# A change to a kernel

A Trainium2 kernel in Tile. Each change is traced through the code before it is run; then its result is given, and at the end why.

## The inputs

From the reference program:

~~~python
D_MODEL = 1024
BATCH = 1
SEQ = 1024
DEPTH = 2
DEC_BATCH = 1
DEC_SEQ = 32
PAST_LEN = 512
CHUNK = 64
Q_BLOCK = 128
N_MIXERS = 2
N_SSD = (DEPTH + 1) // 2
N_SB = DEPTH // 2
SSD_EXPAND = 2
D_INNER = SSD_EXPAND * D_MODEL
SSD_HEADDIM = 64
SSD_HEADS = D_INNER // SSD_HEADDIM
SSD_GROUPS = 8
SSD_HPG = SSD_HEADS // SSD_GROUPS
SSD_STATE = 128
SSD_CONV = 4
CONV_DIM = D_INNER + 2 * SSD_GROUPS * SSD_STATE
D_IN_PROJ = 2 * D_INNER + 2 * SSD_GROUPS * SSD_STATE + SSD_HEADS
SB_HEADS = 16
SB_HEADDIM = D_MODEL // SB_HEADS
SB_SCALE = 1.0 / math.sqrt(SB_HEADDIM)
D_FF = 4 * D_MODEL
EPS = 1e-6
kernel_name = 'hybrid_ssd_stickbreaking_stream_step'
_first_inputs = setup_inputs
_narrow_inputs = setup_inputs
~~~

The reference program's inputs, by name, type and shape:

~~~text
x_prompt: float32 [1, 1024, 1024]
x_sample: float32 [1, 32, 1024]
state_ssm: float32 [1, 1, 32, 64, 128]
state_conv: float32 [1, 1, 3, 4096]
cache_k: float32 [1, 1, 512, 16, 64]
cache_v: float32 [1, 1, 512, 16, 64]
norm_mix: float32 [2, 1024]
norm_mlp: float32 [2, 1024]
ssd_in_w: float32 [1, 1024, 6176]
ssd_conv_w: float32 [1, 4, 4096]
ssd_conv_b: float32 [1, 4096]
ssd_dt_bias: float32 [1, 32]
ssd_a_log: float32 [1, 32]
ssd_d: float32 [1, 32]
ssd_norm_w: float32 [1, 2048]
ssd_out_w: float32 [1, 2048, 1024]
sb_qkv_w: float32 [1, 1024, 3072]
sb_q_gain: float32 [1, 64]
sb_k_gain: float32 [1, 64]
sb_out_w: float32 [1, 1024, 1024]
mlp_up: float32 [2, 1024, 4096]
mlp_down: float32 [2, 4096, 1024]
~~~

## The kernel

This version passes the check below. Parts that the changes do not touch are left out, as marked.

~~~python
from contextlib import ExitStack
import concourse.bass as bass
import concourse.tile as tile
from concourse import mybir
from concourse._compat import with_exitstack
F32 = mybir.dt.float32
F32R = mybir.dt.float32r
BF16 = mybir.dt.bfloat16
I32 = mybir.dt.int32
AF = mybir.ActivationFunctionType
ALU = mybir.AluOpType
PSUM = bass.MemoryType.PSUM
D = 1024
SEQ = 1024
DEC = 32
T = SEQ + DEC
KD = D // 128
NG = 3
GW = T // NG
QW = T // 4
GRP = [slice(g * GW, (g + 1) * GW) for g in range(NG)]
EPS = 1e-6
PAST = 512
C_ONES = 0
C_BLK = 128
C_ID = 256
C_MASK = 384
C_NMIX = 512
C_NMLP = C_NMIX + 16
C_CW = C_NMLP + 16
C_CB = C_CW + 128
C_SC = C_CB + 32
C_DTB = C_SC + 96
C_AL = C_DTB + 1
C_DS = C_AL + 1
C_NW = C_DS + 16
C_QG = C_NW + 16
C_KG = C_QG + 1
C_HALF = C_KG + 1
NC_COLS = C_HALF + 4
def weave(main, side, lead=0):
    n, m = len(main), len(side)
    j = 0
    for i, f in enumerate(main):
        f()
        want = max(i + 1 - lead, 0) * m // (n - lead)
        while j < want:
            side[j]()
            j += 1
    while j < m:
        side[j]()
        j += 1
def late(make, n):
    box = []
    def go(i):
        if i == 0:
            box.extend(make())
            assert len(box) == n, len(box)
        box[i]()
    return [lambda i=i: go(i) for i in range(n)]
@with_exitstack
def hybrid_step(ctx: ExitStack, tc: tile.TileContext, xt, cst, cbf, w_in, w_out, w_up0, w_dn0, w_qkv, w_o,
                w_up1, w_dn1, ssm0, ck, cv, y_o, pssm_o, sssm_o, conv_o, pk_o, v_o):
    nc = tc.nc
    ve, sc, gp, te = nc.vector, nc.scalar, nc.gpsimd, nc.tensor
    dma = nc.sync.dma_start
    cp = ctx.enter_context(tc.tile_pool(name="cp", bufs=1))
    ap = ctx.enter_context(tc.tile_pool(name="ap", bufs=1))
    wp = ctx.enter_context(tc.tile_pool(name="wp", bufs=1))
    hx = ctx.enter_context(tc.tile_pool(name="hx", bufs=1))
    dp = ctx.enter_context(tc.tile_pool(name="dp", bufs=1, space=bass.MemoryType.DRAM))
    cs = cp.tile([128, NC_COLS], F32, name="cs", tag="cs")
    cb16 = cp.tile([128, 320], BF16, name="cb16", tag="cb16")
# ... lines 74 to 76 left out
    def col(c, n=1):
        return cs[:, c:c + n]
    rstd = ap.tile([128, T], F32, name="rstd", tag="rstd")
    xg = {}
    rota = {"ws": [0, 1], "wh": [0, 1, 2], "wl": [0, 1, 2]}
    def wtile(kind, dt, name):
        n = rota[kind].pop(0)
        rota[kind].append(n)
        return wp.tile([128, 1024], dt, name=f"{kind}_{name}", tag=f"{kind}{n}")
    eng = [ve]
    def load_w(src, name):
        st = wtile("ws", F32, name)
        dma(st, src)
        return split_w(st, name)
    def split_w(st, name):
        hi = wtile("wh", F32R, name)
        lo = wtile("wl", F32R, name)
        sc.activation(hi, st, AF.Copy)
        eng[0].tensor_tensor(lo, st, hi.bitcast(F32), op=ALU.subtract)
        return hi, lo
    def gemm(src, xs, pp, evac, name, f0=0, w=None, tag="g", gmajor=False, mid=None, step=4):
        box = {}
        nk = len(xs)
        def start():
            box["w"] = w() if callable(w) else load_w(src, name)
            box["ps"] = [pp.tile([128, 512], F32, name=f"ps_{name}_{g}", tag=tag) for g in range(NG)]
        def kstep(k):
            if k == 0:
                start()
            wh, wl = box["w"]
            xh, xl = xs[k]
            c = k * (1024 // nk) + f0
            for i, (a, b) in enumerate(((wh, xh), (wh, xl), (wl, xh))):
                for g in range(NG):
                    te.matmul(box["ps"][g][:, :GW], a[:, c:c + 128], b[:, GRP[g]],
                              start=(k == 0 and i == 0), stop=(k == nk - 1 and i == 2))
            if k == nk - 1:
                if mid:
                    mid()
                for g in range(NG):
                    evac(g, box["ps"][g][:, :GW])
        def gstep(g, k0):
            if k0 == 0:
                if g == 0:
                    box["w"] = w() if callable(w) else load_w(src, name)
                box["ps"] = pp.tile([128, 512], F32, name=f"ps_{name}_{g}", tag=tag)
            wh, wl = box["w"]
            for k in range(k0, min(k0 + step, nk)):
                xh, xl = xs[k]
                c = k * (1024 // nk) + f0
                for i, (a, b) in enumerate(((wh, xh), (wh, xl), (wl, xh))):
                    te.matmul(box["ps"][:, :GW], a[:, c:c + 128], b[:, GRP[g]],
                              start=(k == 0 and i == 0), stop=(k == nk - 1 and i == 2))
            if k0 + step >= nk:
                evac(g, box["ps"][:, :GW])
        if gmajor:
            return [lambda g=g, k=k: gstep(g, k) for g in range(NG) for k in range(0, nk, step)]
        return [lambda k=k: kstep(k) for k in range(nk)]
    def run(thunks):
        for f in thunks:
            f()
    def xsplit(d, x, gain, name):
        h = ap.tile([128, T], F32R, name=f"xh_{name}", tag=f"xh{d}")
        l = ap.tile([128, T], F32R, name=f"xl_{name}", tag=f"xl{d}")
        if gain is None:
            sc.activation(h, x, AF.Copy)
            ve.tensor_tensor(l, x, h.bitcast(F32), op=ALU.subtract)
        else:
            sc.activation(h, x, AF.Copy, scale=gain)
            ve.scalar_tensor_tensor(l, x, gain, h.bitcast(F32), op0=ALU.mult, op1=ALU.subtract)
        xg[d] = (h, l)
    def rsqrt(m, y, t):
        ve.tensor_scalar(y.bitcast(I32), m.bitcast(I32), 1, None, op0=ALU.logical_shift_right)
        ve.tensor_scalar(y.bitcast(I32), y.bitcast(I32), -1, 0x5F3759DF, op0=ALU.mult, op1=ALU.add)
        for _ in range(3):
            ve.scalar_tensor_tensor(t, m, -0.5, y, op0=ALU.mult, op1=ALU.mult)
            ve.tensor_tensor(t, t, y, op=ALU.mult)
            ve.scalar_tensor_tensor(y, t, 1.5, y, op0=ALU.add, op1=ALU.mult)
    def colsum(pp, tag, lhs, x, name):
        ps = pp.tile([128, 512], F32, name=f"ss_{name}", tag=tag)
        for c in range(4):
            te.matmul(ps[32 * c:32 * c + 32, :QW], lhs, x[:, QW * c:QW * c + QW], start=True, stop=True)
        return ps[:, :QW]
    def spread(y, out, k, name):
        d = dp.tile([4, k, QW], F32, name=f"sd_{name}", tag=f"sd{k}", bufs=2)
        dma(d.rearrange("c h t -> (c h) t"), y[0:128:32 // k, :])
        n = 128 // k
        for h in range(k):
            dma(out[n * h:n * h + n].rearrange("p (c t) -> p c t", c=4), d[:, h, :].partition_broadcast(n))
    class Norm:
        def __init__(self, gain_col, tp, name, tag="sq", bufs=2):
            self.tp, self.name, self.gain, self.tag, self.bufs = tp, name, gain_col, tag, bufs
            self.n = 0
        def scratch(self, name):
            return self.tp.tile([128, T], F32, name=f"{name}_{self.name}", tag=self.tag, bufs=self.bufs)
        def add(self, d, x, sq=None, add=None):
            xsplit(d, x, col(self.gain + d), f"{self.name}{d}")
            if self.n == 0:
                self.acc = self.tp.tile([128, T], F32, name=f"acc_{self.name}", tag="acc", bufs=1)
            s = self.scratch(f"sq{d}") if self.n else self.acc
            if sq is gp:
                gp.tensor_tensor(s, x, x, op=ALU.mult)
            else:
                sc.activation(s, x, AF.Square)
            if self.n:
                (add or (ve if self.n == KD - 1 else gp)).tensor_tensor(self.acc, self.acc, s, op=ALU.add)
            self.n += 1
        def finish(self, pp, tag="g", square=False):
            ps = colsum(pp, tag, ones[:, :32], self.acc, self.name)
            m, y, t = (self.acc[:, QW * i:QW * i + QW] for i in range(3))
            ve.tensor_scalar(m, ps, 1.0 / D, EPS, op0=ALU.mult, op1=ALU.add)
            if square:
                ve.reciprocal(y, m)
            else:
                rsqrt(m, y, t)
            spread(y, rstd, 1, self.name)
    def ssd_layer():
        acs_d = dp.tile([32, T], F32, name="acs_d", tag="acs_d")
        een_d = dp.tile([32, 9], F32, name="een_d", tag="een_d")
        yn_d = dp.tile([16, 128, T], F32, name="yn_d", tag="yn_d")
        st = ExitStack()
        with st:
            sp = st.enter_context(tc.tile_pool(name="sp", bufs=1))
            qp = st.enter_context(tc.tile_pool(name="qp", bufs=2))
            first = ExitStack()
            pg = first.enter_context(tc.tile_pool(name="p0", bufs=6, space=PSUM))
            p1 = first.enter_context(tc.tile_pool(name="p1", bufs=2, space=PSUM))
            pa = None
            pre = [sp.tile([128, T + 6], F32, name=f"pre{i}", tag=f"pre{i}") for i in range(2)]
            for p in pre:
                ve.memset(p[:, 0:3], 0.0)
            w48 = load_w(w_in[48], "i48")
            nm = Norm(C_NMIX, qp, "n0", tag="cv")
            for d in range(KD):
                x = hx.tile([128, T], F32, name=f"x0_{d}", tag=f"h{d}")
                dma(x, xt[d])
                if d == 0:
                    dma(cs, cst)
                nm.add(d, x, gp if d % 2 else sc, ve)
            dma(cb16, cbf)
            SW = 288
            dtT = sp.tile([128, 9, 32], F32, name="dtT", tag="dtT")
            ddT = sp.tile([128, 9, 32], F32, name="ddT", tag="ddT")
            naT = sp.tile([128, 9, 32], F32, name="naT", tag="naT")
            een = sp.tile([128, 32, 9], F32, name="een", tag="een")
            def P32(n):
                return qp.tile([128, SW], F32, name=n, tag=n, bufs=1)
            v, dt, u, s, s2, q, acs, rs = (P32(n) for n in ("dtv", "dt", "dtu", "dts", "dts2", "dtq", "acs", "rs"))
            ve.memset(v[:, 256:SW], 0.0)
            def dt_evac(g, ps):
                t0, t1 = g * GW, (g + 1) * GW
                for sg in range(5):
                    lo, hi = max(256 * sg, t0), min(256 * sg + 256, t1, T)
                    if lo < hi:
                        p0, c0 = (32 * sg, lo - 256 * sg) if sg < 4 else (0, lo - 768)
                        ve.tensor_tensor(v[p0:p0 + 32, c0:c0 + hi - lo], ps[96:128, lo - t0:hi - t0],
                                         rstd[96:128, lo:hi], op=ALU.mult)
            def dt_chain():
                na = qp.tile([128, 1], F32, name="na", tag="na", bufs=1)
# ... lines 236 to 241 left out
                ve.tensor_tensor(s, s, u, op=ALU.mult)
                sc.activation(s2, s, AF.Square)
                ve.tensor_scalar(q, s2, 2.0 / 17, 2.0 / 15, op0=ALU.mult, op1=ALU.add)
                for c in (13, 11, 9, 7, 5, 3, 1):
# ... lines 246 to 249 left out
                ve.tensor_scalar(u, dt, na[:, 0:1], -1.0, op0=ALU.mult, op1=ALU.mult)
                gp.memset(rs, 1.0)
                for c in range(3):
                    gp.memset(rs[:, 128 * c:128 * c + 1], 0.0)
                ve.tensor_tensor_scan(acs, rs, u, 0.0, op0=ALU.mult, op1=ALU.add)
                ee = qp.tile([128, 3], F32, name="ee", tag="ee", bufs=1)
                for c in range(3):
# ... lines 257 to 270 left out
            def dt_tokens():
                for src, dst, scl, n in ((dt, dtT, 1.0, "dt"), (s, ddT, 1.0, "dd"), (acs, naT, -1.0, "na")):
                    ps = pg.tile([128, 512], F32, name=f"tp_{n}", tag="g")
                    for c in range(2):
                        te.transpose(ps[:, 128 * c:128 * c + 128], src[:, 128 * c:128 * c + 128], ident)
                    te.transpose(ps[0:32, 256:288], src[0:32, 256:SW], ident[0:32, 0:32])
                    sc.activation(dst[:, 0:8, :].rearrange("p (s c) h -> p c s h", c=2),
                                  ps[:, 0:256].rearrange("p (c s h) -> p c s h", c=2, h=32), AF.Copy, scale=scl)
                    sc.activation(dst[0:32, 8, :], ps[0:32, 256:288], AF.Copy, scale=scl)
            cwh = sp.tile([128, 160], F32, name="cwh", tag="cwh")
            sc.activation(cwh, cs[:, C_CW:C_CW + 160], AF.Copy, scale=0.5)
            cvo = sp.tile([128, 32, 6], F32, name="cvo", tag="cvo")
            slots = {}
            cnt = [0]
            def conv_tile(g, kind):
# ... lines 286 to 290 left out
                def evac(gi, ps):
                    lo, hi = gi * GW, (gi + 1) * GW
                    if hi <= SEQ:
                        ve.tensor_tensor(p[:, 3 + lo:3 + hi], ps, rstd[:, GRP[gi]], op=ALU.mult)
                    else:
                        n = SEQ - lo
                        ve.tensor_tensor(p[:, 3 + lo:3 + SEQ], ps[:, :n], rstd[:, lo:SEQ], op=ALU.mult)
                        ve.tensor_tensor(p[:, 6 + SEQ:], ps[:, n:], rstd[:, SEQ:], op=ALU.mult)
                        post()
                def post():
# ... lines 301 to 304 left out
                    a = qp.tile([128, T + 6], F32, name=f"cv_{g}{kind}", tag="cv", bufs=2)
# ... lines 306 to 309 left out
                    o = hx.tile([128, T], F32, name=f"s_{g}{kind}", tag=f"h{4 * (g % 2) + slot}")
# ... lines 311 to 316 left out
            def z_tile(g, j, gmajor=True):
                fi = 6 * g + 4 + j
                box = {}
                def slot():
                    if g == 7:
                        return hx.tile([128, T], F32, name=f"z_{g}{j}", tag=f"h{j}")
                    return qp.tile([128, T], F32, name=f"z_{g}{j}", tag=f"z{j}", bufs=1)
                def evac(gi, ps):
                    if gi == 0:
                        box["z"] = slot()
                    z = box["z"]
                    ve.scalar_tensor_tensor(z[:, GRP[gi]], ps, 0.5, rstd[:, GRP[gi]], op0=ALU.mult, op1=ALU.mult)
                    if gi == NG - 1:
                        t = qp.tile([128, T + 6], F32, name=f"zt_{g}{j}", tag="cv", bufs=2)
                        sc.activation(t[:, :T], z, AF.Tanh)
                        ve.scalar_tensor_tensor(z, t[:, :T], 1.0, z, op0=ALU.add, op1=ALU.mult)
                        slots[g, f"z{j}"] = z
                return gemm(w_in[fi], [xg[k] for k in range(KD)], pg, evac, f"i{fi}", gmajor=gmajor)
            def scan_thunks(g):
                out = []
                box = {}
                def stage_a(c):
# ... lines 339 to 341 left out
                    ab = qp.tile([128, 4, 128], F32, name=f"ab_{g}_{c}", tag="ab", bufs=3)
                    dma(ab[:, :, :w], acs_d[4 * g:4 * g + 4, tk].partition_broadcast(128))
                    A = pa.tile([128, 512], F32, name=f"pa_{g}_{c}", tag="pa", bufs=2)
# ... lines 345 to 348 left out
                    L = qp.tile([128, 4, 128], F32, name=f"L_{g}_{c}", tag="L")
# ... lines 350 to 354 left out
                    xd = qp.tile([128, 2, 256], F32, name=f"xd_{g}_{c}", tag="xd")
# ... lines 356 to 359 left out
                    bt = qp.tile([128, 128], F32, name=f"bt_{g}_{c}", tag="bt")
# ... lines 361 to 366 left out
                def stage_b(c):
# ... lines 368 to 370 left out
                    if c == 8:
                        h = qp.tile([128, 256], F32, name=f"h0_{g}", tag="hst", bufs=3)
# ... lines 373 to 377 left out
                    Bp = pa.tile([128, 512], F32, name=f"pb_{g}_{c}", tag="pb", bufs=2)
# ... lines 379 to 384 left out
                    hn = qp.tile([128, 256], F32, name=f"h_{g}_{c}", tag="hst", bufs=3)
                    if h is None:
                        ve.tensor_copy(hn, Bp[:, 256:512])
                    else:
                        ht = qp.tile([128, 256], F32, name=f"ht_{g}_{c}", tag="ht", bufs=1)
# ... lines 390 to 401 left out
                for c in range(9):
                    out.append(lambda c=c: stage_a(c))
                    if c > 0:
                        out.append(lambda c=c: stage_b(c - 1))
                out.append(lambda: stage_b(8))
                return out
            def gate(g):
                ys = [slots[g, f"x{j}"] for j in range(2)]
                box = {}
                def scratch(n):
                    return qp.tile([128, T + 6], F32, name=f"{n}_{g}", tag="cv", bufs=2)[:, :T]
                def a():
                    box["s"] = [scratch(f"gs{j}") for j in range(2)]
                    e = ve if g == 7 else gp
                    for j in range(2):
                        e.tensor_tensor(ys[j], ys[j], slots[g, f"z{j}"], op=ALU.mult)
                        sc.activation(box["s"][j], ys[j], AF.Square)
                    e.tensor_tensor(box["s"][0], box["s"][0], box["s"][1], op=ALU.add)
                def b():
                    s = box["s"][0]
                    ps = colsum(pa, "pb", ones[:, :32], s, f"g{g}")
                    m, y, t = (s[:, QW * i:QW * i + QW] for i in range(3))
                    ve.tensor_scalar(m, ps, 1.0 / 256, EPS, op0=ALU.mult, op1=ALU.add)
                    rsqrt(m, y, t)
                    spread(y, box["s"][1], 1, f"g{g}")
                def c():
                    for j in range(2):
                        ve.scalar_tensor_tensor(ys[j], ys[j], col(C_NW + 2 * g + j), box["s"][1],
                                                op0=ALU.mult, op1=ALU.mult)
                        dma(yn_d[2 * g + j], ys[j])
                return [a, b, c]
            run(gemm(None, [xg[k] for k in range(KD)], pg, dt_evac, "dt", w=lambda: w48, mid=lambda: nm.finish(p1)))
            run(conv_tile(0, "B"))
            run(conv_tile(0, "C"))
            dt_chain()
            run(conv_tile(0, "x0"))
            run(conv_tile(0, "x1"))
            dt_tokens()
            first.close()
            pg = st.enter_context(tc.tile_pool(name="pg", bufs=4, space=PSUM, reuse_waits="tile"))
            pa = st.enter_context(tc.tile_pool(name="pa", bufs=2, space=PSUM, reuse_waits="tile"))
            eng[0] = gp
            X = []
            def stage(b):
                return lambda i: (sp, f"pre{i}") if i < 2 else (qp, f"z{i - 2}")
            for g in range(8):
                main, side = [], scan_thunks(g)
                gt = gate(g - 1) if g > 0 else []
                if g > 0:
                    main += z_tile(g - 1, 0) + z_tile(g - 1, 1)
                if g < 7:
                    for k in ("B", "C", "x0", "x1"):
                        main += gt[0:1] + conv_tile(g + 1, k)
                        gt = gt[1:]
                else:
                    main += gt[0:1] + z_tile(7, 0) + gt[1:2] + z_tile(7, 1, False) + gt[2:3]
                    out0 = late(lambda: down_block(w_out[0], load_o(yn_d, 0, None, stage(0), 1), X, pg, "o0",
                                                   gmajor=True), 24)
                    main += [lambda: X.extend(load_x(xt, (2, 3, 4, 5, 0, 1, 6, 7), range(2)))] + out0[:6]
                weave(main, side, 1 if g == 7 else 4)
            eng[0] = ve
            dma(conv_o, cvo)
            gt = gate(7)
            gt[0]()
            X += load_x(xt, (2, 3, 4, 5, 0, 1, 6, 7), range(2, 8))
            main = out0[6:] + late(lambda: down_block(w_out[1], load_o(yn_d, 1, None, stage(1), 1), X, pg, "o1",
                                                      gmajor=True), 24)
            run(main[:5] + gt[1:2] + main[5:10] + gt[2:] + main[10:])
        return yn_d, X
    def mlp_pools(st, stp, name):
        mp = st.enter_context(tc.tile_pool(name=f"mp{name}", bufs=2, reuse_waits="tile"))
        pp = stp.enter_context(tc.tile_pool(name=f"pp{name}", bufs=8, space=PSUM, reuse_waits="tile"))
        return mp, pp
    def accum(X, d, name, scaled=None, add=None):
        def f(g, ps):
            if scaled:
                v = scaled.tile([128, GW], F32, name=f"sx_{name}{d}{g}", tag="v", bufs=3)
                ve.tensor_tensor(v, ps, rstd[:, GRP[g]], op=ALU.mult)
                add.tensor_tensor(X[d][:, GRP[g]], X[d][:, GRP[g]], v, op=ALU.add)
            else:
                ve.tensor_tensor(X[d][:, GRP[g]], X[d][:, GRP[g]], ps, op=ALU.add)
        return f
    def down_block(src, xs, X, pp, name, done=None, gmajor=False, step=4, scaled=None, add=None, take=None):
        out = []
        box = {}
        def weights(dpair, j):
            if j == 0:
                box["w"] = take() if take else load_w(src[dpair], f"{name}_{dpair}")
            return box["w"]
        for dpair in range(4):
            for j in range(2):
                d = 2 * dpair + j
                out += gemm(None, xs, pp, accum(X, d, name, scaled, add), f"{name}_{d}", f0=128 * j,
                            w=lambda dpair=dpair, j=j: weights(dpair, j), gmajor=gmajor, step=step)
                if done:
                    out.append(lambda d=d: done(d))
        return out
    def mlp(X, nm, w_up, w_dn, mp, pp, name, done):
        mids = {}
        def up(f):
            def evac(g, ps):
                if g == 0:
                    mids[f] = (mp.tile([128, T], F32R, name=f"mh_{name}{f}", tag="mh", bufs=6),
                               mp.tile([128, T], F32R, name=f"ml_{name}{f}", tag="ml", bufs=6))
                h, l = mids[f]
                v = mp.tile([128, GW], F32, name=f"v_{name}{f}{g}", tag="v", bufs=3)
                sc.activation(v, ps, AF.Relu)
                sc.activation(h[:, GRP[g]], v, AF.Square)
                gp.tensor_tensor(v, v, v, op=ALU.mult)
                ve.tensor_tensor(l[:, GRP[g]], v, h[:, GRP[g]].bitcast(F32), op=ALU.subtract)
            run(gemm(w_up[f], [xg[k] for k in range(KD)], pp, evac, f"u{name}{f}"))
        for f in range(6):
            up(f)
            if f == 1:
                nm.finish(pp, square=True)
        for b in range(8):
            run(down_block(w_dn[b], [mids[4 * b + i] for i in range(4)], X, pp, f"d{name}{b}",
                           done if b == 7 else None, scaled=mp, add=gp if b < 7 else ve))
            for f in range(4 * b + 6, min(4 * b + 10, 32)):
                up(f)
    def attention(o_d, x_d, aa, pp, close_pp, k0):
        at = aa.enter_context(tc.tile_pool(name="at", bufs=1, reuse_waits="tile"))
        pools = {}
        xs = [xg[k] for k in range(KD)]
        data = {}
        extras = []
        done = [0]
        spare = [(kind, rota[kind].pop()) for kind in ("wh", "wl", "ws")]
        todo = [(w_qkv[3 * hp + j], f"{hp}{j}") for hp, j in
                [(0, 1), (0, 2), (1, 0)] + [t for hp in range(1, 8) for t in ((hp, 1), (hp, 2), (hp + 1, 0))][:-1]]
        todo += [(w_o[0, i], f"p{i}") for i in range(4)]
        staged, ready = [], []
        def fetch():
            if todo:
                src, name = todo.pop(0)
                st = wtile("ws", F32, name)
                dma(st, src)
                staged.append((st, name))
        def split():
            if staged:
                ready.append(split_w(*staged.pop(0)))
                fetch()
        def later(n, *fs):
            extras.extend((done[0] + n, f) for f in fs)
            extras.sort(key=lambda e: e[0])
        def take(n=10):
            later(n, split)
            return ready.pop(0)
        h = [(hx, f"h{i}") for i in range(8)]
        w = [(wp, f"{kind}{i}") for kind, i in spare]
        places = h[:5] + w[:1] + h[5:] + w[1:] + [(at, "qx")]
        def operand(hp, n, name):
            pool, tag = places[n + 6 * (hp % 2)]
            return pool.tile([128, SEQ], F32R, name=name, tag=tag)
        def project(hp, j, first=False):
            box = {"r": k0}
            nm = f"{'kqv'[j]}{hp}"
            def stat_tile(shape, name):
                return (pools["w"].tile(shape, F32, name=name, tag="w") if pools else
                        pp.tile(shape, F32, name=name, tag="g"))
            def evac(g, ps):
                if j == 1:
                    q_evac(g, ps)
                else:
                    if g == 0:
                        box["r"] = at.tile([128, T], F32, name=f"raw_{nm}", tag="raw", bufs=2)
                    ve.tensor_tensor(box["r"][:, GRP[g]], ps, rstd[:, GRP[g]], op=ALU.mult)
                if g == NG - 1:
                    parts = (kparts, qparts, vparts)[j]()
                    if first:
                        data[hp, j, "parts"] = [f for _, f in parts]
                    else:
                        for n, f in parts:
                            later(n, f)
            def q_evac(g, ps):
                if g == 0:
                    box["sq"] = at.tile([128, T], F32, name=f"sq_{nm}", tag="rs", bufs=1)
                    data[hp, j] = [tuple(operand(hp, n + hd, f"q_{nm}{hd}{n}") for n in (2, 4)) for hd in range(2)]
                    qs = at.tile([128, 2 * DEC], F32, name=f"qs_{hp}", tag="qs", bufs=2)
                    gp.memset(qs, 0.0)
                    data[hp, "qs"] = qs
                sc.activation(box["sq"][:, GRP[g]], ps, AF.Square)
                n = min(GW, SEQ - g * GW)
                t = slice(g * GW, g * GW + n)
                halves = [(slice(64 * i, 64 * i + 64), slice(64 - 64 * i, 128 - 64 * i)) for i in range(2)]
                for (h, _), (a, _) in zip(data[hp, j], halves):
                    sc.activation(h[a, t], ps[a, :n], AF.Copy)
                for hd, (h, l) in enumerate(data[hp, j]):
                    a, b = halves[hd]
                    ve.tensor_tensor(l[a, t], ps[a, :n], h[a, t].bitcast(F32), op=ALU.subtract)
                    if g == NG - 1:
                        ve.tensor_scalar(data[hp, "qs"][a, DEC * hd:DEC * hd + DEC], ps[a, n:], col(C_QG)[a], None,
                                         op0=ALU.mult)
                        dma(h[b].bitcast(F32), h[a].bitcast(F32))
                        dma(l[b].bitcast(F32), l[a].bitcast(F32))
            def vparts():
                r = box["r"]
                V = at.tile([128, 9, 128], F32, name=f"V_{hp}", tag="V", bufs=2)
                data[hp, "V"] = V
                def tr(c0, n):
                    ps = stat_tile([128, 4, 128], f"vt_{hp}{c0}")
                    w = 32 if c0 == 8 else 128
                    for c in range(c0, c0 + n):
                        te.transpose(ps[0:w, c - c0, :], r[:, 128 * c:128 * c + w], ident)
                    sc.activation(V[0:w, c0:c0 + n, :], ps[0:w, :n, :], AF.Copy)
                    if c0 == 8:
                        data[hp, "ready"] = True
                return [(0, lambda: dma(v_o[hp], r)), (2, lambda: tr(0, 4)), (2+1, lambda: tr(4, 4)), (2+2, lambda: tr(8, 1))]
            def qparts():
                m, y, t = (at.tile([128, 17], F32, name=f"{n}_{nm}", tag=n, bufs=2) for n in ("qm", "qy", "qt"))
                sn = at.tile([128, 2, 17], F32, name=f"qn_{nm}", tag="qn", bufs=2)
                gp.memset(m, 1.0)
                def stat():
                    ps = stat_tile([128, 512], f"ss_{nm}")
                    for c in range(8):
                        te.matmul(ps[:, 2 * c:2 * c + 2], box["sq"][:, 128 * c:128 * c + 128], blk[:, 0:128:64],
                                  start=True, stop=True)
                    for hd in range(2):
                        te.matmul(ps[32 * hd:32 * hd + 32, 16:17], box["sq"][:, SEQ:], blk[:, 64 * hd:64 * hd + 1],
                                  start=True, stop=True)
                    for r, c in ((128, slice(0, 16)), (64, slice(16, 17))):
                        ve.scalar_tensor_tensor(m[0:r, c], ps[0:r, c], 1.0 / 64, em[0:r, c], op0=ALU.mult, op1=ALU.add)
                def norm():
                    rsqrt(m, y, t)
                    for i, f in enumerate((-0.125, 0.125)):
                        ve.tensor_scalar(sn[:, i, :], y, f, None, op0=ALU.mult)
                    data[hp, "scale"] = sn
                return [(2, stat), (3, norm)]
            def kparts():
                r = box["r"]
                m = at.tile([128, T], F32, name=f"sq_{nm}", tag="sq", bufs=1)
                v = [m[:, QW * i:QW * i + QW] for i in range(3)]
                def stat():
                    ps = colsum(pools["w"] if pools else pp, "w" if pools else "g", blk[:, 48:80], m, nm)
                    ve.tensor_scalar(v[0], ps, 1.0 / 64, EPS, op0=ALU.mult, op1=ALU.add)
                    rsqrt(*v)
                    rs = at.tile([128, T], F32, name=f"rs_{nm}", tag="rs", bufs=1)
                    spread(v[1], rs, 2, nm)
                    data[hp, "rs"] = rs
                def rest(hd):
                    if hd == 0:
                        ve.scalar_tensor_tensor(r, r, col(C_KG), data[hp, "rs"], op0=ALU.mult, op1=ALU.mult)
                        dma(pk_o[hp], r)
                        ks = at.tile([128, DEC], F32, name=f"ks_{hp}", tag="ks", bufs=2)
                        ve.tensor_copy(ks, r[:, SEQ:])
                        data[hp, "ks"] = ks
                        data[hp, 0] = []
                    a, b = (slice(64 * i, 64 * i + 64) for i in (hd, 1 - hd))
                    h = operand(hp, hd, f"k_{nm}{hd}")
                    sc.activation(h[a], r[a, :SEQ], AF.Copy, scale=col(C_QG)[a])
                    ve.scalar_tensor_tensor(h[b], r[a, :SEQ], col(C_QG)[a], h[a].bitcast(F32),
                                            op0=ALU.mult, op1=ALU.subtract)
                    data[hp, 0].append(h)
                return [(1, lambda: sc.activation(m, r, AF.Square)), (4, stat), (18, lambda: rest(0)), (20, lambda: rest(1))]
            if hp == j == 0:
                return [f for _, f in kparts()]
            return gemm(None, xs, pp if first else pools["g"], evac, nm, w=(lambda: ready.pop(0)) if first else take,
                        gmajor=not first, step=1)
        def stick(z, W, np_, nm, sn):
            p = at.tile([128, SEQ], F32, name=f"p_{nm}", tag="p", bufs=2)
            b = at.tile([128, SEQ], F32, name=f"b_{nm}", tag="b", bufs=4)
            for t, f in ((p, 0), (b, 1)):
                c = 0
                for ps, w in z:
                    sc.activation(t[0:np_, c:c + w], ps[0:np_, :w], AF.Sigmoid, scale=sn[0:np_, f])
                    c += w
            ve.tensor_tensor_scan(p[0:np_, 1:W][:, ::-1], p[0:np_, 1:W][:, ::-1], p[0:np_, 1:W][:, ::-1], 1.0,
                                  op0=ALU.mult, op1=ALU.bypass)
            gp.tensor_tensor(b[0:np_, 0:W - 1], b[0:np_, 0:W - 1], p[0:np_, 1:W], op=ALU.mult)
            return b
        class Unit:
            def __init__(self, hp, i, h):
                self.hp, self.i, self.h = hp, i, h
                self.cost = 0.375 * (i + 1) + 0.1
                self.pieces = [(c0, min(4, i + 1 - c0)) for c0 in range(0, i + 1, 4)]
                self.ps, self.wt = {}, {}
            def scores(self):
                hp, i, h = self.hp, self.i, self.h
                k, (qh, ql) = data[hp, 0][h], data[hp, 1][h]
                W = 128 * (i + 1)
                nz = 1 if W <= 512 else 2
                n = W // nz
                qb = slice(128 * i, 128 * i + 128)
                zs = []
                for pc in range(nz):
                    z = pools["z"].tile([128, 512], F32, name=f"z_{hp}{i}{h}{pc}", tag="z")
                    nn = max(n, 256)
                    kc = slice(pc * n, pc * n + nn)
                    te.matmul(z[:, :nn], qh[:, qb], k[:, kc], start=True, stop=False)
                    te.matmul(z[:, :nn], ql[:, qb], k[:, kc], start=False, stop=(pc < nz - 1))
                    if pc == nz - 1:
                        te.matmul(z[:, n - 128:n], cb16[:, 0:128], cb16[:, 128:256], start=False, stop=True)
                    zs.append((z, n))
                self.b = stick(zs, W, 128, f"{hp}{i}{h}", data[hp, "scale"][:, :, 2 * i + h:2 * i + h + 1])
            def transposes(self, c0, n):
                nm = f"{self.hp}{self.i}{self.h}{c0}"
                ps = pools["w"].tile([128, 4, 128], F32, name=f"wt_{nm}", tag="w")
                for c in range(n):
                    te.transpose(ps[:, c, :], self.b[:, 128 * (c0 + c):128 * (c0 + c) + 128], ident)
                wt = at.tile([128, 4, 128], F32, name=f"wts_{nm}", tag="wt", bufs=4)
                if c0 == 0:
                    sc.activation(wt[:, :n, :], ps[:, :n, :], AF.Copy)
                else:
                    ve.tensor_copy(wt[:, :n, :], ps[:, :n, :])
                self.wt[c0] = wt
            def products(self, c0, n):
                hp, i, h = self.hp, self.i, self.h
                V = data[hp, "V"]
                if h == 0 and c0 == 0:
                    data[hp, "o"] = pools["o"].tile([128, 512], F32, name=f"o_{hp}{i}", tag="o")
                o = data[hp, "o"]
                for c in range(n):
                    te.matmul(o[64 * h:64 * h + 64, :128], V[:, c0 + c, 64 * h:64 * h + 64], self.wt[c0][:, c, :],
                              start=(c0 + c == 0), stop=(c0 + c == i))
                if h == 1 and c0 + n == i + 1:
                    O = at.tile([128, 128], F32, name=f"O_{hp}{i}", tag="O", bufs=2)
                    sc.activation(O, o[:, :128], AF.Copy)
                    dma(o_d[hp, :, 128 * i:128 * i + 128], O)
        class Sample:
            cost = 4.0
            pieces = [(0, 5)]
            def __init__(self, hp):
                self.hp = hp
            def scores(self):
                hp = self.hp
                k = at.tile([128, PAST], F32, name=f"ck_{hp}", tag="ck", bufs=1)
                dma(k, ck[hp])
                self.cv = at.tile([128, 4, 128], F32, name=f"cv_{hp}", tag="cvs", bufs=1)
                dma(self.cv, cv[hp])
                z0 = pools["z"].tile([128, 512], F32, name=f"zs_{hp}", tag="z")
                z1 = pools["z"].tile([128, 512], F32, name=f"zt_{hp}", tag="z")
                qs = data[hp, "qs"]
                te.matmul(z0[0:64, :PAST], qs, k, start=True, stop=True)
                te.matmul(z1[0:64, :DEC], qs, data[hp, "ks"], start=True, stop=False)
                te.matmul(z1[0:64, :DEC], cb16[:, 0:64], cb16[:, 256:288], start=False, stop=True)
                self.b = stick([(z0, PAST), (z1, DEC)], PAST + DEC, 64, f"s{hp}",
                               data[hp, "scale"][:, :, 16:17])
            def transposes(self, c0, n):
                hp = self.hp
                ps = pools["w"].tile([128, 8, 64], F32, name=f"wt_s{hp}", tag="w")
                for c in range(5):
                    w = 128 if c < 4 else DEC
                    te.transpose(ps[0:w, c, :], self.b[0:64, 128 * c:128 * c + w], ident[0:64, 0:64])
                self.wt = at.tile([128, 5, 64], F32, name=f"wts_s{hp}", tag="wt", bufs=4)
                sc.activation(self.wt[:, 0:4, :], ps[:, 0:4, :], AF.Copy)
                sc.activation(self.wt[0:DEC, 4, :], ps[0:DEC, 4, :], AF.Copy)
            def products(self, c0, n):
                hp, wt = self.hp, self.wt
                o = pools["o"].tile([128, 512], F32, name=f"o_s{hp}", tag="o")
                for c in range(4):
                    te.matmul(o[:, :64], self.cv[:, c, :], wt[:, c, :], start=(c == 0), stop=False)
                te.matmul(o[:, :64], data[hp, "V"][0:DEC, 8, :], wt[0:DEC, 4, :], start=False, stop=True)
                O = at.tile([128, DEC], F32, name=f"Os_{hp}", tag="Os", bufs=2)
                for h in range(2):
                    r = slice(64 * h, 64 * h + 64)
                    sc.activation(O[r], o[r, DEC * h:DEC * h + DEC], AF.Copy)
                dma(o_d[hp, :, SEQ:], O)
        fetch()
        split()
        with tc.manual_schedule(engines={mybir.EngineType.PE, mybir.EngineType.Activation}):
            kp = project(0, 0, True)
            run(project(0, 1, True))
            kp[0]()
            split()
            ps = pp.tile([128, 512], F32, name="ps_em", tag="g")
            for c in range(8):
                te.matmul(ps[:, 2 * c:2 * c + 2], rstd[0:1, 128 * c:128 * c + 128], ones[0:1, 0:2], start=True, stop=True)
            for hd in range(2):
                te.matmul(ps[32 * hd:32 * hd + 32, 16:17], rstd[0:1, SEQ:], ones[0:1, 0:1], start=True, stop=True)
            em = at.tile([128, 17], F32, name="em", tag="em")
            gp.memset(em, 1.0)
            for r, c in ((128, slice(0, 16)), (64, slice(16, 17))):
                sc.activation(em[0:r, c], ps[0:r, c], AF.Square, scale=EPS ** -0.5)
            ve.reciprocal(em, em)
            gv = project(0, 2, True)
            qp = data[0, 1, "parts"]
            run(gv[:1] + kp[1:2] + qp[:2] + [split] + gv[1:])
            run(kp[2:])
            run(project(1, 0, True) + [split])
            close_pp()
            for n, b in (("g", 2), ("z", 3), ("w", 2), ("o", 1)):
                pools[n] = aa.enter_context(tc.tile_pool(name=f"at{n}", bufs=b, space=PSUM, reuse_waits="tile"))
        for n, f in zip((3, 4, 18, 20), data[1, 0, "parts"]):
            later(n, f)
        units = []
        for hp in range(8):
            units += [Sample(hp)] + [Unit(hp, i, h) for i in range(8) for h in range(2)]
        per = len(units) // 8
        STEP, AHEAD = 0.447, 3
        X = []
        steps = []
        for hp in range(1, 8):
            for h, j in ((hp, 1), (hp, 2), (hp + 1, 0)):
                if h < 8:
                    steps += late(lambda h=h, j=j: project(h, j), NG * KD)
        def fill(n):
            for _ in range(n):
                if extras and extras[0][0] <= done[0]:
                    extras.pop(0)[1]()
                if steps:
                    steps.pop(0)()
                    done[0] += 1
        prev, ys = None, []
        def load_y(i):
            pool, tag = ((at, "sq"), (at, "rs"), (hx, "h3"), (hx, "h4"))[i]
            y = pool.tile([128, T], F32, name=f"y_{i}", tag=tag)
            dma(y, o_d[i])
            return y
        def out(u):
            while (u.hp, "ready") not in data:
                extras.pop(0)[1]()
            for pc in u.pieces:
                u.products(*pc)
        with tc.manual_schedule(engines={mybir.EngineType.PE, mybir.EngineType.Activation}):
            first = data[0, 2, "parts"]
            for n in range(AHEAD):
                units[n].scores()
                first[n]()
            later(2, *first[AHEAD:])
            for hp in range(8):
                mine = units[per * hp:per * hp + per]
                if hp < 7:
                    share = round(len(steps) / (7 - hp))
                else:
                    for i in range(4):
                        xsplit(i, ys[i], None, f"y{i}")
                    X += load_x(x_d, range(8))
                    steps += down_block(None, [xg[i] for i in range(4)], X, pools["g"], "p0", gmajor=True, step=1,
                                        take=lambda: take(20))
                    share = 60
                if hp == 6:
                    later(share - 8, lambda: ys.extend(load_y(i) for i in range(4)))
                given, spent = 0, 0.0
                total = sum(u.cost for u in mine) + STEP * share
                for n, u in enumerate(mine):
                    if per * hp + n + AHEAD < len(units):
                        units[per * hp + n + AHEAD].scores()
                    spent += u.cost
                    want = round((total * (n + 1) / per - spent) / STEP)
                    k = max(0, min(want, share) - given)
                    if n == per - 1:
                        k = share - given
                    given += k
                    fill(k // 2)
                    for pc in u.pieces:
                        u.transposes(*pc)
                    fill(k - k // 2)
                    if prev:
                        out(prev)
                    prev = u
            fill(4)
            out(prev)
            while steps or extras:
                fill(1)
        for kind, n in spare:
            rota[kind].append(n)
        return X
    def load_x(src, order, ds=range(KD)):
        X = [hx.tile([128, T], F32, name=f"X_{src.tensor.name}{d}", tag=f"h{order[d]}") for d in ds]
        for d, x in zip(ds, X):
            dma(x, src[d])
        return X
    def load_o(src, b, tp, tag, bufs=2, mids=False):
        xs = []
        for i in range(4):
            pool, t = tag(i) if callable(tag) else (tp, tag)
            y = pool.tile([128, T], F32, name=f"yl_{pool.name}{b}{i}", tag=t, bufs=bufs)
            dma(y, src[4 * b + i])
            if mids:
                xs.append((tp.tile([128, T], F32R, name=f"yh_{tp.name}{b}{i}", tag="mh", bufs=6),
                           tp.tile([128, T], F32R, name=f"yo_{tp.name}{b}{i}", tag="ml", bufs=6)))
                sc.activation(xs[i][0], y, AF.Copy)
                ve.tensor_tensor(xs[i][1], y, xs[i][0].bitcast(F32), op=ALU.subtract)
            else:
                xsplit(4 * (b % 2) + i, y, None, f"y{b}{i}")
                xs.append(xg[4 * (b % 2) + i])
        return xs
    yn_d, X = ssd_layer()
    x_d = dp.tile([KD, 128, T], F32, name="x_d", tag="x_d")
    o_d = dp.tile([KD, 128, T], F32, name="o_d", tag="o_d")
    stp = ExitStack()
    with ExitStack() as st:
        mp, pp = mlp_pools(st, stp, "a")
        nm = Norm(C_NMLP, mp, "n1")
        nm2 = Norm(C_NMIX + 8, mp, "n2")
        for b in range(2, 4):
            run(down_block(w_out[b], load_o(yn_d, b, mp, "sq", mids=b == 3), X, pp, f"o{b}",
                           (lambda d: nm.add(d, X[d])) if b == 3 else None))
        def done(d):
            dma(x_d[d], X[d])
            nm2.add(d, X[d])
        mlp(X, nm, w_up0, w_dn0, mp, pp, "a", done)
        k0 = hx.tile([128, T], F32, name="raw_k0", tag="h6")
        run(gemm(w_qkv[0], [xg[k] for k in range(KD)], pp,
                 lambda g, ps: ve.tensor_tensor(k0[:, GRP[g]], ps, rstd[:, GRP[g]], op=ALU.mult), "k0",
                 mid=lambda: nm2.finish(pp)))
    with ExitStack() as st:
        X = attention(o_d, x_d, st, pp, stp.close, k0)
    with ExitStack() as st:
        mp, pp = mlp_pools(st, st, "b")
        nm = Norm(C_NMLP + 8, mp, "n3")
        run(down_block(w_o[1], load_o(o_d, 1, mp, "sq", mids=True), X, pp, "p1", lambda d: nm.add(d, X[d])))
        mlp(X, nm, w_up1, w_dn1, mp, pp, "b", lambda d: dma(y_o[d], X[d]))
def _layout(i):
    import ml_dtypes
    import numpy as np
    def tiles(w, kt, fw):
        k, f = w.shape
        a = w.reshape(k // (128 * kt), kt, 128, f // fw, fw).transpose(0, 3, 2, 1, 4)
        return np.ascontiguousarray(a.reshape(k // (128 * kt), f // fw, 128, kt * fw))
    def cols(v):
        return v.reshape(-1, 128).T
    a = {}
    x = np.concatenate([i["x_prompt"][0], i["x_sample"][0]], axis=0)
    a["xt"] = np.ascontiguousarray(x.T).reshape(KD, 128, T)
    c = np.zeros((128, NC_COLS), np.float32)
    r = np.arange(128)
    c[:, C_ONES:C_ONES + 128] = 1.0
    c[:, C_BLK:C_BLK + 128] = (r[:, None] // 64 == r[None] // 64)
    c[:, C_ID:C_ID + 128] = np.eye(128)
    c[:, C_MASK:C_MASK + 128] = np.where(r[None] >= r[:, None], 0.0, -1e30)
    c[:, C_NMIX:C_NMIX + 16] = cols(i["norm_mix"])
    c[:, C_NMLP:C_NMLP + 16] = cols(i["norm_mlp"])
    c[:, C_CW:C_CW + 128] = i["ssd_conv_w"][0].reshape(4, 32, 128).transpose(2, 1, 0).reshape(128, 128)
    c[:, C_CB:C_CB + 32] = cols(i["ssd_conv_b"])
    c[:, C_SC:C_SC + 96] = i["state_conv"][0, 0].reshape(3, 32, 128).transpose(2, 1, 0).reshape(128, 96)
    c[:, C_DTB] = np.tile(i["ssd_dt_bias"][0], 4)
    c[:, C_AL] = np.tile(i["ssd_a_log"][0], 4)
    c[:, C_DS:C_DS + 16] = cols(np.repeat(i["ssd_d"][0], 64))
    c[:, C_NW:C_NW + 16] = cols(i["ssd_norm_w"])
    c[:, C_QG] = np.tile(i["sb_q_gain"][0], 2)
    c[:, C_KG] = np.tile(i["sb_k_gain"][0], 2)
# ... lines 934 to 957 left out
_INS = ["xt", "cst", "cbf", "w_in", "w_out", "w_up0", "w_dn0", "w_qkv", "w_o", "w_up1", "w_dn1", "ssm0", "ck", "cv"]
_OUTS = {"y": (KD, 128, T), "pssm": (8, 128, 256), "sssm": (8, 128, 256), "conv": (128, 32, 6),
         "pk": (8, 128, T), "v": (8, 128, T)}
def kernel(**inputs):
# ... lines 962 to 967 left out
    for n in _INS:
        arrays[f"in_{n}"] = lay[n]
        args.append(nc.dram_tensor(f"in_{n}", lay[n].shape, mybir.dt.from_np(lay[n].dtype), kind="ExternalInput").ap())
    for n, s in _OUTS.items():
        args.append(nc.dram_tensor(f"out_{n}", s, F32, kind="ExternalOutput").ap())
# ... lines 973 to 976 left out
def _unlay(o):
    import numpy as np
    c = np.ascontiguousarray
    def tokens(a):
        return a.reshape(D, T).T
    y, k, v = tokens(o["y"]), tokens(o["pk"]), tokens(o["v"])
    conv = o["conv"].transpose(2, 1, 0).reshape(6, 4096)
    ps, ss = (c(o[n].transpose(0, 2, 1)).reshape(1, 1, 32, 64, 128) for n in ("pssm", "sssm"))
    heads = (1, 1, -1, 16, 64)
    return (c(y[None, :SEQ]), c(y[None, SEQ:]), ps, c(conv[None, None, 0:3]),
            c(k[:SEQ]).reshape(heads), c(v[:SEQ]).reshape(heads), ss, c(conv[None, None, 3:6]),
            c(k[SEQ:]).reshape(heads), c(v[SEQ:]).reshape(heads))
~~~

## The check

Each version is built for the chip and then run in the instruction-level simulator with its race detector on. The run must end, and the outputs must be finite and agree with the reference within bounds. A version can fail by a data race, a semaphore race, a deadlock, NaN or inf, wrong values, a read of memory that it has not written, or a refusal by the build. The simulator fills memory that was never written with NaN and refuses most reads of bytes that still belong to an earlier tile. Tile gives a tile its slot at its first write; tiles of one tag take their slots in the order in which the code first writes them, while other ready work may be reordered; a deadlock over slots is found when the kernel is built. The race detector takes semaphore waits and drains, with what follows from them, as order. Queue order serves between TensorE's matmuls and transposes, except in the row-tile case below; on another engine it does not order a compute instruction's write after an earlier compute instruction's read, whatever the distance. It also counts as data races, when nothing orders them, two engines on one PSUM bank and 32-partition quadrant, reads included; two matmuls from different row tiles of one tiling mode into one bank and quadrant; and two Pool instructions in which different Q7 cores both read or both write the same 16 partitions, the cores being counted from each operand's start partition. A wait on an engine's compute instruction covers its earlier compute instructions. Most reads of SBUF or PSUM bytes last written under another tensor's name are refused, padding included.

## Change 1, to the kernel above

~~~diff
--- before.py
+++ after.py
@@ -575,7 +575,7 @@
                             later(n, f)
             def q_evac(g, ps):
                 if g == 0:
-                    box["sq"] = at.tile([128, T], F32, name=f"sq_{nm}", tag="rs", bufs=1)
+                    box["sq"] = at.tile([128, T], F32, name=f"sq_{nm}", tag="sq", bufs=1)
                     data[hp, j] = [tuple(operand(hp, n + hd, f"q_{nm}{hd}{n}") for n in (2, 4)) for hd in range(2)]
                     qs = at.tile([128, 2 * DEC], F32, name=f"qs_{hp}", tag="qs", bufs=2)
                     gp.memset(qs, 0.0)
@@ -652,7 +652,7 @@
                     ve.scalar_tensor_tensor(h[b], r[a, :SEQ], col(C_QG)[a], h[a].bitcast(F32),
                                             op0=ALU.mult, op1=ALU.subtract)
                     data[hp, 0].append(h)
-                return [(1, lambda: sc.activation(m, r, AF.Square)), (4, stat), (18, lambda: rest(0)), (20, lambda: rest(1))]
+                return [(1, lambda: sc.activation(m, r, AF.Square)), (3, stat), (18, lambda: rest(0)), (20, lambda: rest(1))]
             if hp == j == 0:
                 return [f for _, f in kparts()]
             return gemm(None, xs, pp if first else pools["g"], evac, nm, w=(lambda: ready.pop(0)) if first else take,
~~~

### Trace

1. The diff.
 - Hunk 1: in `q_evac`, the tile `sq_{nm}` of the q projection leaves tag "rs" (bufs=1) for tag "sq" (bufs=1). Pool `at`, shape [128, T] F32, unchanged.
 - Hunk 2: in `kparts`, the delay of `stat` goes from 4 steps to 3. It affects only the parts queued by `later`.

2. Users of the two tags after the change. Tag "sq": the q squares, the k tile `m = at.tile([128, T], F32, name=f"sq_{nm}", tag="sq", bufs=1)`, and y_0 in `load_y`. Tag "rs": `rs_{nm}` in the k `stat`, and y_1. All "sq" tiles are [128, 1056] F32, so the slot keeps its size and no SBUF growth arises. One slot serves both the q squares and m.

3. Steady state, for one k and the following q. Does the shared slot hold there? Say the k projection of pair 2 ends at step s. Square writes m due s+1; `stat` reads m by `colsum`, writes v[0..2] in it and spreads v[1], due s+3. The q projection of pair 2 is gmajor with step=1, so its g=0 evac falls about s+8. At most one extra is popped per step, but the few parts due there leave room before s+8. The q squares then wait for the spread DMA, already issued. The q `stat` is due two steps after that projection's end, about s+26, and the next m is written only after 48 further steps of v and k. The alternation closes in the middle trips.

4. Does delay 3 put `stat` ahead of Square? Square is due at 1 and the list is sorted by due time, stably; Square stays ahead. For pair 1, `zip((3, 4, 18, 20), data[1, 0, "parts"])` gives its own delays, so hunk 2 does not reach it. Hunk 2 closes.

5. The first pair's k and q parts, written out by hand, since they do not go through `later`. Code order inside `tc.manual_schedule(engines={PE, Activation})`:
 - `kp = project(0, 0, True)`: `kparts` calls tile() for m, with no write.
 - `run(project(0, 1, True))`: at the last kstep the evac for g=0,1,2 writes `sc.activation(box["sq"][:, GRP[g]], ps, AF.Square)`. This is the first write in tag "sq", so q0's squares take the slot.
 - `kp[0]()`: `sc.activation(m, r, AF.Square)`, on ScalarE, the second tile of tag "sq".
 - em matmuls, em activations, then `run(gv[:1] + kp[1:2] + qp[:2] + [split] + gv[1:])`.

6. What frees q0's slot before m's write? The readers of `box["sq"]` are the matmuls in the q `stat`: `te.matmul(ps[:, 2 * c:2 * c + 2], box["sq"][:, ...], blk[:, 0:128:64], ...)` for c=0..7 and the two on `box["sq"][:, SEQ:]`. These are `qp[0]`, after `kp[1]` in the list. No earlier read completes the tile.

7. Can TensorE reach `qp[0]` first? `kp[1]` is the k `stat`: `colsum(..., m, nm)`, four matmuls with `x[:, QW * c:QW * c + QW]` on m. They stand ahead of the `qp[0]` matmuls in TensorE's order. The block names PE and Activation as manually scheduled, which by its name keeps those two in code order; the Trainium skill says also that MATMULs start and complete in program order. So:
 - Square(m) on ScalarE waits for the slot, that is for the `qp[0]` matmuls;
 - the `qp[0]` matmuls stand behind the `kp[1]` colsum on TensorE;
 - the colsum waits for Square(m).
 This is a closed cycle.

8. Does the earlier tile() call of m alter it? A slot is given at first write, so q0 is first. If m were given the slot first instead, q0's Square, ahead of Square(m) on ScalarE, would wait for m's release, which needs Square(m) behind it: again a cycle.

9. Why did the old tag not close one? There m had "sq" alone. Only the spread DMA into rs of `kp[1]` waited for q0's squares, and `qp[0]`'s matmuls need neither rs nor that DMA. TensorE went on and freed the slot.

10. Remaining places: y_0 takes "sq" near the end of pair 6's share, when q7's `stat` has long been queued, so nothing new arises there. The operands keep dtype and shape, so legality is unchanged. The left-out lines do not bear on this block.

11. Weighing: the steady state alternates cleanly, but the prologue writes two tiles of a one-slot tag before reading the first, with the reads in the wrong order on TensorE. The cycle follows from code order on two fixed engines, independent of timing, and it precedes any value being wrong. The forecast is a slot deadlock, found at the build.

Verdict before the run: it deadlocks (chance of passing: 4 in 100).

### Result

The version deadlocked.

~~~text
DeadlockException: Deadlock detected!
Tile ws_10_16084 (needed by I-16085, InstDMACopy from kernel.py::538) is waiting for a slot of tag 'ws0' of pool 'wp' (bufs=1); all of that tag's slots are held by ws_02_15966.
Tile qs_2_17356 (needed by I-17357, InstMemset from kernel.py::581) is waiting for a slot of tag 'qs' of pool 'at' (bufs=2); all of that tag's slots are held by qs_0_16051, qs_1_16507.
Tile qm_q2_17481 (needed by I-17485, InstMemset from kernel.py::613) is waiting for a slot of tag 'qm' of pool 'at' (bufs=2); all of that tag's slots are held by qm_q0_16074, qm_q1_16636.
Tile ck_1_17103 (needed by I-17104, InstDMACopy from kernel.py::728) is waiting for a slot of tag 'ck' of pool 'at' (bufs=1); all of that tag's slots are held by ck_0_16348.
Tile cv_1_17105 (needed by I-17106, InstDMACopy from kernel.py::730) is waiting for a slot of tag 'cvs' of pool 'at' (bufs=1); all of that tag's slots are held by cv_0_16350.
Tile sq_k0_15970 (needed by I-16079, InstActivation from kernel.py::655) is waiting for a slot of tag 'sq' of pool 'at' (bufs=1); all of that tag's slots are held by sq_q0_16046.
If the tiles on a line above must be live at the same time, raise bufs= for their tag or give some of them another tag.
  line 973, in kernel: with tile.TileContext(nc) as tc:
~~~

## Trying a fix

Step 7 found it: sq_k0_15970, needed by I-16079 at line 655, waits for the one 'sq' slot held by sq_q0_16046. With q0's squares kept in "sq" and written ahead of m, the repair must put qp[0] ahead of kp[1] on TensorE, and Square(m) behind the ScalarE split that feeds gv[0], which otherwise closes a second cycle.

~~~diff
--- before.py
+++ after.py
@@ -762,5 +762,4 @@
             kp = project(0, 0, True)
             run(project(0, 1, True))
-            kp[0]()
             split()
             ps = pp.tile([128, 512], F32, name="ps_em", tag="g")
@@ -776,5 +775,5 @@
             gv = project(0, 2, True)
             qp = data[0, 1, "parts"]
-            run(gv[:1] + kp[1:2] + qp[:2] + [split] + gv[1:])
+            run(gv[:1] + qp[:1] + kp[:2] + qp[1:2] + [split] + gv[1:])
             run(kp[2:])
             run(project(1, 0, True) + [split])
~~~

ScalarE now runs the split and the em activations before Square(m); TensorE runs em, gv[0] and the q matmuls before colsum, so every wait points backward. Live PSUM tiles come to six of eight at most: three for gv, one each for em, q stat and colsum. Later, m2's Square and stat fall at steps 72 and 74, q2's first squares at 79. SBUF totals stay. A slipped extra or a hidden scheduling wait remains the risk. Chance of passing: 88 in 100.

The patched version passed the check.

The run confirms the new order, q0's stay in "sq" and the delay of 3 together, not on a chip. The patch cures the fault and gives up m's early Square, which now follows the em activations. Two words are too strong: "must" does not hold for the split, since with `kp[0]()` left in place, `qp[:1]` ahead of `gv[:1]`, and so of `kp[1:2]`, would by the code serve too (not run); "six of eight at most" leaves out q0's projection tiles, perhaps still being evacuated.

## Why change 1 failed

A one-slot tag must not need its next tile before the last reader of its present one, on any path held in code order. The rule comes from slots given at first write and from `tc.manual_schedule`, which names PE and Activation. Before the change "rs" protected these lines: q0's squares and m had separate slots, so m's Square and colsum, which also stood ahead of the freeing matmuls, did not wait for those matmuls, and the matmuls did not need the spread into "rs".

On a chip. The build stops while the instructions are being ordered, so no program exists and nothing reaches a chip.

On a chip. The build stops while the instructions are being ordered, so no program exists and nothing reaches a chip.

The trace in hindsight. The forecast was right, by the real cause; steps 5 to 7 decided it.

Step 7 did not mention the second link: the `split()` whose weights `gv[:1]` needs stood behind m's Square on ScalarE. Step 7's own cycle stands without it. Its reading of `manual_schedule` rested on the name, and the results agree with it.

Step 3's doubt is settled: the patched version keeps "sq" for all q squares and the delay of 3. Step 9 correctly names why "rs" was safe, though its "alone" holds only until y_0, which took "sq" later in that version too. The patched run showed no further fault.

To carry over. When a tile moves to another tag with one slot, write out the hand-ordered prologue as well as the steady loop: on each engine held in code order, the last readers of the first tile must not stand behind anything that needs the second, directly or through waits on other engines.
